# A change to a kernel

A Trainium2 kernel in Tile. Each change is traced through the code before it is run; then its result is given, and at the end why.

## The inputs

From the reference program:

~~~python
D_MODEL = 2048
BATCH = 1
SEQ = 256
DEPTH = 2
GRID_W = 64
MLA_HEADS = 8
Q_LORA = 512
KV_LORA = 512
QK_NOPE = 128
QK_ROPE = 64
V_HEAD = 128
ROPE_THETA = 10000.0
Q_BLOCK = 128
NA_HEADS = 8
NA_HEAD_DIM = 128
NA_KH = 8
NA_KW = 16
D_FF = 4 * D_MODEL
EPS = 1e-6
MLA_W = MLA_HEADS * V_HEAD
NA_W = NA_HEADS * NA_HEAD_DIM
IN_WIDTHS = (Q_LORA, KV_LORA, QK_ROPE, NA_W, NA_W, NA_W, D_MODEL, D_MODEL)
IN_SPLITS = tuple(int(v) for v in np.cumsum(IN_WIDTHS)[:-1])
IN_TOTAL = int(sum(IN_WIDTHS))
kernel_name = "hybrid_mla_natten_sqrelu_encoder"
_drawn_inputs = setup_inputs
def setup_inputs(seed: int = 0) -> dict:
    key = jax.random.key(seed)
    ks = jax.random.split(key, 16)
    f32 = jnp.float32
    def w(k, shape, fan_in):
        return jax.random.normal(k, shape, f32) * fan_in ** -0.5
    def gain(k, shape):
        return 1.0 + 0.01 * jax.random.normal(k, shape, f32)
    return {
        "x": jax.random.normal(ks[0], (BATCH, SEQ, D_MODEL), f32),
        "norm_mix": gain(ks[1], (DEPTH, D_MODEL)),
        "w_in": w(ks[2], (DEPTH, D_MODEL, IN_TOTAL), D_MODEL),
        "norm_qa": gain(ks[3], (DEPTH, Q_LORA)),
        "w_uq": w(ks[4], (DEPTH, Q_LORA, MLA_HEADS * (QK_NOPE + QK_ROPE)), Q_LORA),
        "norm_kva": gain(ks[5], (DEPTH, KV_LORA)),
        "w_ukv": w(ks[6], (DEPTH, KV_LORA, MLA_HEADS * (QK_NOPE + V_HEAD)), KV_LORA),
        "rpb": 0.02 * jax.random.normal(ks[7], (DEPTH, NA_HEADS, 2 * NA_KH - 1, 2 * NA_KW - 1), f32),
        "w_o_mla": w(ks[8], (DEPTH, MLA_W, D_MODEL), MLA_W),
        "w_o_na": w(ks[9], (DEPTH, NA_W, D_MODEL), NA_W),
        "w_out": w(ks[10], (DEPTH, D_MODEL, D_MODEL), D_MODEL),
        "norm_mlp": gain(ks[11], (DEPTH, D_MODEL)),
        "w_ff1": w(ks[12], (DEPTH, D_MODEL, D_FF), D_MODEL),
        "w_ff2": w(ks[13], (DEPTH, D_FF, D_MODEL), D_FF),
        "norm_final": gain(ks[14], (D_MODEL,)),
    }
def setup_inputs(seed=0):
    import zlib
    import numpy as np
    out = dict(_drawn_inputs(seed))
    spreads = {}
    factors = {'norm_mix': 8.0,
     'norm_qa': 8.0,
     'norm_kva': 8.0,
     'rpb': 8.0,
     'norm_mlp': 4.886,
     'norm_final': 5.589}
    for name, (base, spread) in spreads.items():
        noise = np.random.default_rng([zlib.crc32(name.encode()), seed]).standard_normal(out[name].shape)
        drawn = base * np.exp(spread * noise) if base else spread * noise
        out[name] = __import__('jax').numpy.asarray(drawn.astype(out[name].dtype))
    for name, factor in factors.items():
        out[name] = (out[name] * factor).astype(out[name].dtype)
    return out
~~~

## The kernel

This version passes the check below.

~~~python
from contextlib import ExitStack
import concourse.bass as bass
import concourse.tile as tile
from concourse import mybir
from concourse.masks import make_identity
from concourse._compat import with_exitstack
F32 = mybir.dt.float32
F32R = mybir.dt.float32r
AF = mybir.ActivationFunctionType
ALU = mybir.AluOpType
AX = mybir.AxisListType
P = 128
S = 256
D = 2048
DEPTH = 2
LORA = 512
HEADS = 8
NOPE, ROPE, VD = 128, 64, 128
GRID_W = 64
NA_KH, NA_KW = 8, 16
EPS = 1e-6
NEG = -1.0e30
RPB_W = 2 * NA_KW - 1
NC = D // P
C_Q, C_KV, C_KPE, C_QN, C_KN, C_VN, C_GA, C_GB = 0, 512, 1024, 1088, 2112, 3136, 4160, 6208
MLA_SCALE = float((NOPE + ROPE) ** -0.5)
NA_SCALE = float(128 ** -0.5)
G_MIX, G_MLP, G_QA, G_KVA, G_ALL = 0, 2 * NC, 4 * NC, 4 * NC + 8, 4 * NC + 16
NSLOT, SMALL, RBUFS, HBUFS = 44, 8, 3, 4
SPAIRS = (0, 1, 3, 5, 7)
SPACING, LAG1, LAG2 = 6, 13, 3
@with_exitstack
def trunk(ctx: ExitStack, tc: tile.TileContext, x, w_in, w_uq, w_ukv, rpb, w_o_mla, w_o_na,
          w_out, w_ff1, w_ff2, gains, gain_fin, cos, sin, turns, halves, mask, out):
    nc = tc.nc
    const = ctx.enter_context(tc.tile_pool(name="const", bufs=1))
    slots = ctx.enter_context(tc.tile_pool(name="slots", bufs=NSLOT))
    keep = ctx.enter_context(tc.tile_pool(name="keep", bufs=2))
    psum = ctx.enter_context(tc.tile_pool(name="psum", bufs=8, space=bass.MemoryType.PSUM))
    tmp = wpool = None
    hbufs, smalls = HBUFS, SMALL
    def bank():
        return psum.tile([P, 512], F32, tag="bank", name="bank", bufs=8)
    abank = bank
    def pair():
        return slots.tile([P, 512], F32R, tag="slot", name="pair")
    def wide():
        return slots.tile([P, 512], F32, tag="slot", name="wide")
    def small():
        return tmp.tile([P, S], F32, tag="small", name="small", bufs=smalls)
    ident = const.tile([P, P], F32, name="ident")
    make_identity(nc, ident)
    ones = const.tile([P, P], F32, name="ones")
    nc.gpsimd.memset(ones, 1.0)
    mhalf = const.tile([P, 2], F32, name="mhalf")
    nc.gpsimd.memset(mhalf, -0.5)
    g_sb = const.tile([P, G_ALL], F32, name="g_sb")
    nc.scalar.dma_start(g_sb, gains)
    cos_sb = const.tile([P, S], F32, name="cos_sb")
    nc.gpsimd.dma_start(cos_sb, cos)
    sin_sb = const.tile([P, S], F32, name="sin_sb")
    nc.gpsimd.dma_start(sin_sb, sin)
    turn = const.tile([P, P], F32, name="turn")
    nc.gpsimd.dma_start(turn, turns)
    half = const.tile([P, 2], F32, name="half")
    nc.gpsimd.dma_start(half, halves)
    mask_sb = const.tile([P, GRID_W], F32, name="mask_sb")
    nc.gpsimd.dma_start(mask_sb, mask)
    xt = [const.tile([P, D], F32, name=f"xt{t}") for t in range(2)]
    pending, queued, clock = [], [], [0, -100]
    def tick():
        clock[0] += 1
        for i, (ready, gen) in enumerate(pending):
            if ready <= clock[0]:
                advance(i)
                return
        if queued and clock[0] - clock[1] >= SPACING:
            clock[1] = clock[0]
            pending.append((clock[0], queued.pop(0)))
            advance(len(pending) - 1)
    def advance(i):
        gen = pending[i][1]
        lag = next(gen, None)
        if lag is None:
            pending.pop(i)
        else:
            pending[i] = (clock[0] + lag, gen)
    def drain():
        while pending or queued:
            if pending:
                clock[0] = max(clock[0], pending[0][0])
            tick()
    def start(gen, lag):
        pending.append((clock[0] + lag, gen))
    def have(acts, k):
        while acts[k] is None:
            advance(min(range(len(pending)), key=lambda i: pending[i][0]))
        return acts[k]
    def split(dst, src, scale=1.0):
        nc.scalar.activation(dst[:, :S], src, AF.Copy, scale=scale)
        if isinstance(scale, float) and scale == 1.0:
            nc.vector.tensor_tensor(dst[:, S:], src, dst[:, :S].bitcast(F32), op=ALU.subtract)
        else:
            nc.vector.scalar_tensor_tensor(dst[:, S:], src, scale, dst[:, :S].bitcast(F32),
                                           op0=ALU.mult, op1=ALU.subtract)
    def weights(w, nk, c0, n, before=None):
        step = 2 if before else 4
        for k0 in range(0, nk, 2):
            if before:
                before(k0)
            if k0 % step == 0:
                raw = wpool.tile([P, 2048], F32, tag="raw", name="raw", bufs=RBUFS)
                raw = raw[:, :step * n].rearrange("p (k n) -> p k n", n=n)
                nc.sync.dma_start(raw, w[k0 * P:(k0 + step) * P, c0:c0 + n].rearrange("(k p) n -> p k n", p=P))
            hi = wpool.tile([P, 1024], F32R, tag="hi", name="hi", bufs=hbufs)
            lo = wpool.tile([P, 1024], F32R, tag="lo", name="lo", bufs=hbufs)
            hi, lo = (t[:, :2 * n].rearrange("p (k n) -> p k n", n=n) for t in (hi, lo))
            src = raw[:, k0 % step:k0 % step + 2]
            nc.scalar.copy(hi, src)
            nc.vector.tensor_tensor(lo, src, hi.bitcast(F32), op=ALU.subtract)
            yield k0, hi, lo
    def weights_twice(w, nk, c0, n):
        raw = wpool.tile([P, 2048], F32, tag="raw", name="raw", bufs=RBUFS)
        raw = raw[:, :nk * n].rearrange("p (k n) -> p k n", n=n)
        nc.sync.dma_start(raw, w[:nk * P, c0:c0 + n].rearrange("(k p) n -> p k n", p=P))
        for k0 in range(0, nk, 8):
            hi = wpool.tile([P, 1024], F32R, tag="hi", name="hi", bufs=hbufs)
            lo = wpool.tile([P, 1024], F32R, tag="lo", name="lo", bufs=hbufs)
            hi, lo = (t.rearrange("p (k e n) -> p k e n", e=2, n=n) for t in (hi, lo))
            src = raw[:, k0:k0 + 8]
            for e in range(2):
                nc.scalar.copy(hi[:, :, e], src)
                nc.vector.tensor_tensor(lo[:, :, e], src, hi[:, :, e].bitcast(F32), op=ALU.subtract)
            hi, lo = (t.rearrange("p k e n -> p k (e n)") for t in (hi, lo))
            yield k0, hi, lo
    def mm_b(ps, wh, wl, a, first, last):
        nc.tensor.matmul(ps, wh, a, start=first, stop=False)
        nc.tensor.matmul(ps[:, :S], wl, a[:, :S], start=False, stop=last)
    def mm_a(ps, a, t, wh, wl, first, last):
        nc.tensor.matmul(ps, a[:, t * P:(t + 1) * P], wh, start=first, stop=False)
        nc.tensor.matmul(ps, a[:, t * P:(t + 1) * P], wl, start=False, stop=False)
        nc.tensor.matmul(ps, a[:, S + t * P:S + (t + 1) * P], wh, start=False, stop=last)
    def mm_3(ps, ah, al, bh, bl, first, last):
        nc.tensor.matmul(ps, ah, bh, start=first, stop=False)
        nc.tensor.matmul(ps, ah, bl, start=False, stop=False)
        nc.tensor.matmul(ps, al, bh, start=False, stop=last)
    def whole(ps):
        h = small()
        nc.scalar.copy(h, ps[:, S:])
        t = small()
        nc.vector.tensor_tensor(t, ps[:, :S], h, op=ALU.add)
        return t
    def gemm_a(w, c0, acts, evac):
        nk = len(acts)
        ps = [bank() for _ in range(2)]
        for k0, wh, wl in weights(w, nk, c0, 512):
            for t in range(2):
                for k in range(k0, k0 + 2):
                    mm_a(ps[t], have(acts, k), t, wh[:, k - k0], wl[:, k - k0], k == 0, k == nk - 1)
                tick()
        for t in range(2):
            evac(t, ps[t])
    def gemm_b(w, c0, acts, evac, before=None, ahead=None):
        nk = len(acts)
        ps = [bank() for _ in range(4)]
        for k0, wh, wl in weights(w, nk, c0, 512, before):
            for m in range(4):
                ms = slice(m * P, (m + 1) * P)
                for k in range(2):
                    mm_b(ps[m], wh[:, k, ms], wl[:, k, ms], have(acts, k0 + k), k0 + k == 0, k0 + k == nk - 1)
                tick()
        if ahead:
            ahead()
        for m in range(4):
            evac(m, ps[m])
    def rows_of(col):
        dg = [keep.tile([P, P], F32, tag="diag", name="diag", bufs=4) for _ in range(2)]
        for t in range(2):
            nc.vector.tensor_scalar_mul(dg[t], ident, col[:, t:t + 1])
        yield 5
        pb = abank()
        for t in range(2):
            nc.tensor.matmul(pb[:, t * P:(t + 1) * P], ones, dg[t], start=True, stop=True)
        row = keep.tile([P, S], F32, tag="rrow", name="rrow", bufs=4)
        nc.vector.tensor_copy(row, pb[:, :S])
        return row
    def root(v, width, name):
        nc.vector.tensor_scalar(v, v, 1.0 / width, EPS, op0=ALU.mult, op1=ALU.add)
        col = keep.tile([P, 2], F32, tag="rcol", name=name, bufs=6)
        nc.gpsimd.tensor_tensor(col, v, mhalf, op=ALU.pow)
        return col
    class Norm:
        def __init__(self, width):
            self.width, self.acc = width, None
        def add(self, t):
            if self.acc is None:
                self.acc = tmp.tile([P, S], F32, tag="acc", name="acc", bufs=2)
                nc.scalar.activation(self.acc, t, AF.Square)
                return
            sq = small()
            nc.scalar.activation(sq, t, AF.Square)
            nc.gpsimd.tensor_tensor(self.acc, self.acc, sq, op=ALU.add)
        def scales(self):
            ps = abank()
            for t in range(2):
                nc.tensor.matmul(ps[:, 2 * t:2 * t + 2], self.acc[:, t * P:(t + 1) * P], ones[:, :2],
                                 start=True, stop=True)
            v = keep.tile([P, 2], F32, tag="var", name="var", bufs=2)
            nc.vector.tensor_copy(v, ps[:, 0:4:2])
            self.col = root(v, self.width, "col")
            self.row = yield from rows_of(self.col)
    class RowNorm:
        def __init__(self):
            self.sums = keep.tile([P, 2, 4], F32, tag="sums", name="sums", bufs=2)
        def add(self, t, c4):
            junk = keep.tile([P, 512], F32, tag="junk", name="junk", bufs=1)
            nc.scalar.activation(junk, xt[t][:, c4 * 512:(c4 + 1) * 512], AF.Square,
                                 accum_out=self.sums[:, t, c4:c4 + 1])
        def scale(self):
            v = keep.tile([P, 2], F32, tag="var", name="var", bufs=2)
            nc.vector.tensor_reduce(v, self.sums, axis=AX.X, op=ALU.add)
            self.col = root(v, D, "col")
        def scales(self):
            self.scale()
            self.half = keep.tile([P, 2], F32, tag="rcol", name="half", bufs=6)
            nc.vector.tensor_scalar_mul(self.half, self.col, 0.5)
            self.row = yield from rows_of(self.col)
    def operand(f, strassen):
        a11, a21, a12, a22, s1, s2, s3, s4 = (f[:, i] for i in range(8))
        if strassen:
            nc.gpsimd.tensor_tensor(s1, a21, a22, op=ALU.add)
            nc.gpsimd.tensor_tensor(s2, s1, a11, op=ALU.subtract)
            nc.gpsimd.tensor_tensor(s4, a12, s2, op=ALU.subtract)
            nc.gpsimd.tensor_tensor(s3, a21, a11, op=ALU.subtract)
        hi, lo = [], []
        for i in range(0, 8 if strassen else 4, 4):
            src = f[:, i:i + 4].rearrange("p a q -> p (a q)")
            h, lw = pair(), pair()
            nc.scalar.copy(h, src)
            nc.vector.tensor_tensor(lw, src, h.bitcast(F32), op=ALU.subtract)
            hi += [h[:, i * P:(i + 1) * P] for i in range(4)]
            lo += [lw[:, i * P:(i + 1) * P] for i in range(4)]
        return hi, lo
    def turned_pair(src, c, dst, j):
        tp = abank()
        for i in range(2):
            for t in range(2):
                nc.tensor.transpose(tp[:, (2 * i + t) * P:(2 * i + t + 1) * P],
                                    src(t)[:, (2 * c + i) * P:(2 * c + i + 1) * P], ident)
        f = tmp.tile([P, 8, P], F32, tag="f", name="f", bufs=2)
        nc.scalar.activation(f[:, :4].rearrange("p a q -> p (a q)"), tp, AF.Copy, scale=0.5)
        dst[j] = operand(f, j in SPAIRS)
        return
        yield
    def gemm_s(w, c0, acts, evac):
        n = len(acts)
        b = {}
        count = {}
        total = {i: 0 for i in range(1, 9)}
        for j in range(n):
            for i in (range(1, 8) if j in SPAIRS else (2, 3, 4, 4 + 4)):
                total[i] += 3 if j in SPAIRS else 6
        def mm3(i, ah, al, wh, wl):
            if i not in b:
                b[i], count[i] = bank(), 0
            for x, y in ((ah, wh), (ah, wl), (al, wh)):
                count[i] += 1
                nc.tensor.matmul(b[i], x, y, start=count[i] == 1, stop=count[i] == total[i])
        def half(src):
            hi = wpool.tile([P, 1024], F32R, tag="hi", name="hi", bufs=hbufs)[:, :src.shape[-1]]
            lo = wpool.tile([P, 1024], F32R, tag="lo", name="lo", bufs=hbufs)[:, :src.shape[-1]]
            nc.scalar.copy(hi, src)
            nc.vector.tensor_tensor(lo, src, hi.bitcast(F32), op=ALU.subtract)
            return [(hi[:, i:i + 512], lo[:, i:i + 512]) for i in range(0, src.shape[-1], 512)]
        for j in range(n):
            raw = wpool.tile([P, 2048], F32, tag="raw", name="raw", bufs=RBUFS)
            nc.sync.dma_start(raw.rearrange("p (k n) -> p k n", n=1024),
                              w[2 * j * P:(2 * j + 2) * P, c0:c0 + 1024].rearrange("(k p) n -> p k n", p=P))
            if j not in SPAIRS:
                for k in range(2):
                    left, right = half(raw[:, k * 1024:(k + 1) * 1024])
                    ah, al = have(acts, j)
                    for i, t, side in ((2, 0, right), (3, 0, left), (4, 1, right), (8, 1, left)):
                        mm3(i, ah[2 * k + t], al[2 * k + t], *side)
                        if t:
                            tick()
                continue
            b12, b11, b22, b21 = (raw[:, i:i + 512] for i in range(0, 2048, 512))
            t13 = wpool.tile([P, 1024], F32, tag="t", name="t13", bufs=4)
            nc.gpsimd.tensor_tensor(t13.rearrange("p (a n) -> p a n", a=2),
                                    b12.rearrange("p (a n) -> p a n", a=1).to_broadcast([P, 2, 512]),
                                    raw[:, 512:1536].rearrange("p (a n) -> p a n", a=2), op=ALU.subtract)
            t24 = wpool.tile([P, 1024], F32, tag="t", name="t24", bufs=4)
            nc.gpsimd.tensor_tensor(t24[:, :512], b22, t13[:, :512], op=ALU.subtract)
            nc.vector.tensor_tensor(t24[:, 512:], b21, t24[:, :512], op=ALU.subtract)
            w11, w22 = half(raw[:, 512:1536])
            w21, = half(b21)
            w1, w3 = half(t13)
            w2, w4 = half(t24)
            (a11, _, a12, a22, s1, s2, s3, s4), low = have(acts, j)
            (l11, _, l12, l22, r1, r2, r3, r4) = low
            mm3(1, a11, l11, *w11)
            mm3(2, a12, l12, *w21)
            tick()
            mm3(3, s4, r4, *w22)
            mm3(5, s1, r1, *w1)
            tick()
            mm3(7, s3, r3, *w3)
            mm3(6, s2, r2, *w2)
            tick()
            mm3(4, a22, l22, *w4)
        evac(b)
    def turned(src, c4, dst, scale):
        for c in range(0, 4, 2):
            tp = abank()
            for i in range(2):
                for t in range(2):
                    nc.tensor.transpose(tp[:, (2 * i + t) * P:(2 * i + t + 1) * P],
                                        src(t)[:, (c + i) * P:(c + i + 1) * P], ident)
            for i in range(2):
                a = pair()
                split(a, tp[:, i * S:(i + 1) * S], scale(4 * c4 + c + i))
                dst[4 * c4 + c + i] = a
            yield 1
    def turned_x(c4, dst, g0):
        return turned(lambda t: xt[t][:, c4 * 512:(c4 + 1) * 512], c4, dst, lambda c: g_sb[:, g0 + c:g0 + c + 1])
    def normed(norm, src, g):
        a = pair()
        split(a, src, g_sb[:, g:g + 1])
        norm.add(src)
        return a
    def rope(t, put):
        pr = abank()[:, :S]
        nc.tensor.matmul(pr, turn, t, start=True, stop=True)
        u = small()
        nc.vector.tensor_tensor(u, pr, sin_sb, op=ALU.mult)
        nc.vector.tensor_tensor(t, t, cos_sb, op=ALU.mult)
        nc.vector.tensor_tensor(t, t, u, op=ALU.add)
        put(t)
        return
        yield
    def softmax_pv(s, scale, vt, j, put):
        nmx = tmp.tile([P, 2], F32, tag="nmx", name="nmx", bufs=4)
        nc.vector.tensor_reduce(nmx, s, axis=AX.X, op=ALU.max, negate=True)
        if scale != 1.0:
            nms = tmp.tile([P, 2], F32, tag="nmx", name="nms", bufs=4)
            nc.vector.tensor_scalar_mul(nms, nmx, scale)
            nmx = nms
        p = tmp.tile([P, 2, S], F32, tag="sp", name="p", bufs=3)
        sm = tmp.tile([P, 2], F32, tag="sm", name="sm", bufs=4)
        for b in range(2):
            nc.scalar.activation(p[:, b], s[:, b], AF.Exp, bias=nmx[:, b:b + 1], scale=scale,
                                 accum_out=sm[:, b:b + 1])
        inv = tmp.tile([P, 2], F32, tag="inv", name="inv", bufs=4)
        nc.vector.reciprocal(inv, sm)
        for b in range(2):
            nc.vector.tensor_scalar_mul(p[:, b], p[:, b], inv[:, b:b + 1])
        yield LAG1
        pt = abank().rearrange("p (k q) -> p k q", k=2)
        for k in range(2):
            for b in range(2):
                nc.tensor.transpose(pt[:, k, b * P:(b + 1) * P], p[:, b, k * P:(k + 1) * P], ident)
        pp = tmp.tile([P, 2, 512], F32R, tag="pp", name="pp", bufs=2)
        nc.scalar.copy(pp[:, :, :S], pt)
        nc.vector.tensor_tensor(pp[:, :, S:], pt, pp[:, :, :S].bitcast(F32), op=ALU.subtract)
        yield LAG2
        po = abank()[:, :S]
        js = slice(j * P, (j + 1) * P)
        for k in range(2):
            mm_3(po, vt[k][0][:, js], vt[k][1][:, js], pp[:, k, :S], pp[:, k, S:], k == 0, k == 1)
        o = pair()
        split(o, po)
        put(o)
    def values(ps, col, t):
        vh = slots.tile([P, 512], F32R, tag="slot", name="vh")
        vl = slots.tile([P, 512], F32R, tag="slot", name="vl")
        nc.scalar.activation(vh, ps, AF.Copy, scale=col[:, t:t + 1])
        nc.vector.scalar_tensor_tensor(vl, ps, col[:, t:t + 1], vh.bitcast(F32),
                                       op0=ALU.mult, op1=ALU.subtract)
        return vh, vl
    def to_pair(norm, dst):
        def evac(m, ps):
            t = whole(ps)
            nc.vector.tensor_tensor(t, t, norm.row, op=ALU.mult)
            dst[m] = pair()
            split(dst[m], t)
        return evac
    def na_head(l, h, q, k, vt, put):
        mb = tmp.tile([P, 6, GRID_W], F32, tag="mb", name="mb", bufs=2)
        for e in range(2):
            src = rpb[l, h, 5 - e]
            nc.gpsimd.dma_start(
                mb[e * 64:(e + 1) * 64],
                bass.AP(tensor=src.tensor, offset=src.offset + 15,
                        ap=[[RPB_W - 1, GRID_W], [GRID_W * RPB_W, 6], [1, GRID_W]]))
        nc.gpsimd.tensor_tensor(mb, mb, mask_sb.rearrange("p (o k) -> p o k", o=1).to_broadcast(
            [P, 6, GRID_W]), op=ALU.add)
        ps_s = abank().rearrange("p (b k) -> p b k", b=2)
        for b in range(2):
            mm_3(ps_s[:, b], q[:, b * P:(b + 1) * P], q[:, S + b * P:S + (b + 1) * P],
                 k[:, :S], k[:, S:], True, True)
        s = tmp.tile([P, 2, S], F32, tag="sp", name="s", bufs=3)
        for b in range(2):
            nc.vector.scalar_tensor_tensor(
                s[:, b], ps_s[:, b], NA_SCALE, mb[:, 2 - 2 * b:6 - 2 * b].rearrange("p i k -> p (i k)"),
                op0=ALU.mult, op1=ALU.add)
        yield from softmax_pv(s, 1.0, vt, h % 4, put)
    def mla_head(h, qn, qr, kn, ke, vt, put):
        ps_s = abank().rearrange("p (b k) -> p b k", b=2)
        for b in range(2):
            bs, ls = slice(b * P, (b + 1) * P), slice(S + b * P, S + (b + 1) * P)
            mm_3(ps_s[:, b], qn[:, bs], qn[:, ls], kn[:, :S], kn[:, S:], True, False)
            mm_3(ps_s[:, b], qr[0][:, bs], qr[0][:, ls], ke[:, :S], ke[:, S:], False, True)
        yield from softmax_pv(ps_s, MLA_SCALE, vt, h % 2, put)
    def key_pe(ke):
        def put(t):
            for e in range(2):
                ke[e] = pair()
                split(ke[e], t, half[:, e:e + 1])
        return put
    def query_pe(qr):
        def put(t):
            qr[0] = pair()
            split(qr[0], t)
        return put
    def setter(dst, h):
        def put(o):
            dst[h] = o
        return put
    norm = RowNorm()
    xg = [None] * NC
    def load(c4):
        for t in range(2):
            queue = nc.sync if c4 == 0 else nc.scalar
            queue.dma_start(xt[t][:, c4 * 512:(c4 + 1) * 512], x[t * P:(t + 1) * P, c4 * 512:(c4 + 1) * 512])
    def enter(k0):
        if k0 == 0:
            load(0)
        if 2 <= k0 <= 6:
            load(k0 // 2)
        if k0 % 4 == 0:
            enter.gen = turned_x(k0 // 4, xg, G_MIX)
            for t in range(2):
                norm.add(t, k0 // 4)
        next(enter.gen)
    for l in range(DEPTH):
        half_a = ExitStack()
        hbufs, smalls = HBUFS, SMALL
        wpool = half_a.enter_context(tc.tile_pool(name="wpool", bufs=4, reuse_waits="tile"))
        tmp = half_a.enter_context(tc.tile_pool(name="tmp", bufs=2, reuse_waits="tile"))
        wi = w_in[l]
        mix = norm
        def scaled(mix=mix, first=l == 0):
            if first:
                start(mix.scales(), 0)
            if not hasattr(mix, "row"):
                drain()
        att_na, ke = [None] * HEADS, [None] * 2
        for g in range(2):
            qn, kn = [None] * 4, [None] * 4
            gemm_b(wi, C_QN + g * 512, xg, to_pair(mix, qn), enter if l == g == 0 else None,
                   scaled if g == 0 else None)
            gemm_b(wi, C_KN + g * 512, xg, to_pair(mix, kn))
            ps = [bank() for _ in range(2)]
            for k0, wh, wl in weights(wi, NC, C_VN + g * 512, 512):
                for t in range(2):
                    for k in range(k0, k0 + 2):
                        mm_a(ps[t], xg[k], t, wh[:, k - k0], wl[:, k - k0], k == 0, k == NC - 1)
                    tick()
                    tick()
            vt = [values(ps[t], mix.col, t) for t in range(2)]
            for j in range(4):
                h = g * 4 + j
                queued.append(na_head(l, h, qn[j], kn[j], vt, setter(att_na, h)))
        nq, nkv = Norm(LORA), Norm(LORA)
        cq, ckv = [None] * 4, [None] * 4
        def latent(dst, n, g0):
            def evac(m, ps):
                t = whole(ps)
                nc.vector.tensor_tensor(t, t, mix.row, op=ALU.mult)
                dst[m] = normed(n, t, g0 + m)
            return evac
        gemm_b(wi, C_Q, xg, latent(cq, nq, G_QA + 4 * l))
        start(nq.scales(), 10)
        gemm_b(wi, C_KV, xg, latent(ckv, nkv, G_KVA + 4 * l))
        start(nkv.scales(), 10)
        ps = bank()
        for k0, wh, wl in weights_twice(wi, NC, C_KPE, ROPE):
            for k in range(8):
                mm_b(ps, wh[:, k], wl[:, k], xg[k0 + k], k0 + k == 0, k0 + k == NC - 1)
        t = whole(ps)
        nc.vector.tensor_tensor(t, t, mix.row, op=ALU.mult)
        start(rope(t, key_pe(ke)), 4)
        part = {}
        def gate(th):
            def evac(t, ps):
                th[t] = tmp.tile([P, 512], F32, tag="th", name="th", bufs=4)
                nc.scalar.activation(th[t], ps, AF.Tanh, scale=mix.half[:, t:t + 1])
            return evac
        for c4 in range(4):
            th = [None] * 2
            def merge(t, ps):
                part[t, c4] = wide()
                nc.vector.scalar_tensor_tensor(part[t, c4], th[t], 1.0, ps, op0=ALU.add, op1=ALU.mult)
            gemm_a(wi, C_GB + c4 * 512, xg, gate(th))
            if c4 == 0:
                drain()
            gemm_a(w_o_na[l], c4 * 512, att_na, merge)
        att = [None] * HEADS
        for g in range(4):
            qn, kn, qr = [None] * 2, [None] * 2, [None]
            wk = [(wh[:, k], wl[:, k]) for _, wh, wl in weights(w_uq[l], 4, g * 384, 384) for k in range(2)]
            ps = bank()
            for k in range(4):
                mm_b(ps, wk[k][0][:, 2 * NOPE:], wk[k][1][:, 2 * NOPE:], cq[k], k == 0, k == 3)
            tick()
            t = whole(ps)
            nc.vector.tensor_tensor(t, t, nq.row, op=ALU.mult)
            start(rope(t, query_pe(qr)), 3)
            for m in range(2):
                ps = bank()
                ms = slice(m * NOPE, (m + 1) * NOPE)
                for k in range(4):
                    mm_b(ps, wk[k][0][:, ms], wk[k][1][:, ms], cq[k], k == 0, k == 3)
                    if k % 2:
                        tick()
                to_pair(nq, qn)(m, ps)
            wk = [(wh[:, k], wl[:, k]) for _, wh, wl in weights(w_ukv[l], 4, g * 512, 512) for k in range(2)]
            for m in range(2):
                ps = bank()
                ms = slice(m * 256, m * 256 + NOPE)
                for k in range(4):
                    mm_b(ps, wk[k][0][:, ms], wk[k][1][:, ms], ckv[k], k == 0, k == 3)
                    if k % 2:
                        tick()
                to_pair(nkv, kn)(m, ps)
            vv = lambda w: w.rearrange("p (h x) -> p h x", x=NOPE + VD)[:, :, NOPE:]
            vt = []
            for t in range(2):
                ps = bank()[:, :2 * VD]
                for k in range(4):
                    mm_a(ps, ckv[k], t, vv(wk[k][0]), vv(wk[k][1]), k == 0, k == 3)
                    if k % 2:
                        tick()
                v = pair()
                split(v, ps, nkv.col[:, t:t + 1])
                vt.append((v[:, :S], v[:, S:]))
            for j in range(2):
                h = g * 2 + j
                queued.append(mla_head(h, qn[j], qr, kn[j], ke[j], vt, setter(att, h)))
        mg = [None] * (NC // 2)
        for c4 in range(4):
            th = [None] * 2
            def merge(t, ps):
                m = part[t, c4]
                nc.vector.scalar_tensor_tensor(th[t], th[t], 1.0, ps, op0=ALU.add, op1=ALU.mult)
                nc.vector.tensor_tensor(m, m, th[t], op=ALU.add)
            gemm_a(wi, C_GA + c4 * 512, xg, gate(th))
            if c4 == 0:
                drain()
            gemm_a(w_o_mla[l], c4 * 512, att, merge)
        drain()
        half_a.close()
        last = l == DEPTH - 1
        half_b = ExitStack()
        hbufs, smalls = 5, 3
        wpool = half_b.enter_context(tc.tile_pool(name="wpool2", bufs=4, reuse_waits="tile"))
        tmp = half_b.enter_context(tc.tile_pool(name="tmp2", bufs=2, reuse_waits="tile"))
        for c4 in range(4):
            for c in range(2):
                start(turned_pair(lambda t, c4=c4: part[t, c4], c, mg, 2 * c4 + c), 0)
        def residual(g, n=None, then=None):
            def evac(b):
                x11, x12, x21, x22 = (xt[t][:, g * 1024 + 512 * side:g * 1024 + 512 * side + 512]
                                      for t, side in ((0, 1), (0, 0), (1, 1), (1, 0)))
                p1, u2, u3, u4 = (tmp.tile([P, 512], F32, tag="u", name="u", bufs=4) for _ in range(4))
                nc.scalar.copy(p1, b[1])
                nc.vector.tensor_tensor(x11, x11, b[2], op=ALU.add)
                nc.gpsimd.tensor_tensor(x11, x11, p1, op=ALU.add)
                nc.vector.tensor_tensor(x12, x12, b[3], op=ALU.add)
                nc.vector.tensor_tensor(x22, x22, b[8], op=ALU.add)
                nc.vector.tensor_tensor(x22, x22, b[5], op=ALU.add)
                nc.vector.tensor_tensor(u2, p1, b[6], op=ALU.add)
                nc.vector.tensor_tensor(u4, u2, b[5], op=ALU.add)
                nc.vector.tensor_tensor(u3, u2, b[7], op=ALU.add)
                nc.gpsimd.tensor_tensor(x12, x12, u4, op=ALU.add)
                nc.vector.tensor_tensor(x21, x21, b[4], op=ALU.add)
                nc.gpsimd.tensor_tensor(x22, x22, u3, op=ALU.add)
                nc.gpsimd.tensor_tensor(x21, x21, u3, op=ALU.add)
                for c4 in (2 * g, 2 * g + 1):
                    for t in range(2):
                        if n is not None:
                            n.add(t, c4)
                    if then is not None:
                        start(then(c4), 4)
            return evac
        mlp = RowNorm()
        xg = [None] * NC
        for g in range(2):
            gemm_s(w_out[l], g * 1024, mg,
                   residual(g, mlp, lambda c4, xg=xg: turned_x(c4, xg, G_MLP + l * NC)))
        def scaled_mlp():
            start(mlp.scales(), 0)
            while not hasattr(mlp, "row"):
                advance(len(pending) - 1)
        norm = RowNorm()
        nxt = [None] * NC
        NB = 4
        for b in range(NB):
            hid = [None] * (NC // 2)
            def relu2(m, ps, c4):
                if m % 2 == 0:
                    relu2.f = tmp.tile([P, 8, P], F32, tag="f", name="f", bufs=2)
                h = small()
                nc.scalar.copy(h, ps[:, S:])
                t = small()
                nc.vector.tensor_tensor(t, ps[:, :S], h, op=ALU.add)
                nc.vector.scalar_tensor_tensor(t, t, 0.0, mlp.row, op0=ALU.max, op1=ALU.mult)
                nc.scalar.activation(relu2.f[:, 2 * (m % 2):2 * (m % 2) + 2].rearrange("p a q -> p (a q)"), t, AF.Square)
                if m % 2:
                    j = 2 * c4 + m // 2
                    hid[j] = operand(relu2.f, j in SPAIRS)
            for c4 in range(4):
                gemm_b(w_ff1[l], b * D + c4 * 512, xg, lambda m, ps, c4=c4: relu2(m, ps, c4),
                       None, scaled_mlp if b == c4 == 0 else None)
            for g in range(2):
                if b < NB - 1:
                    ev = residual(g)
                elif last:
                    ev = residual(g, norm)
                else:
                    ev = residual(g, norm, lambda c4, nxt=nxt: turned_x(c4, nxt, G_MIX + (l + 1) * NC))
                gemm_s(w_ff2[l][b * D:(b + 1) * D, :], g * 1024, hid, ev)
            if last and b == NB - 2:
                gfin = [wide() for _ in range(4)]
                for c4 in range(4):
                    nc.gpsimd.dma_start(gfin[c4], gain_fin[:, c4 * 512:(c4 + 1) * 512].to_broadcast([P, 512]))
        xg = nxt
        if not last:
            start(norm.scales(), 10)
            while pending:
                drain()
        half_b.close()
    drain()
    norm.scale()
    for c4 in range(4):
        for t in range(2):
            cs = slice(c4 * 512, (c4 + 1) * 512)
            o = wide()
            nc.vector.scalar_tensor_tensor(o, xt[t][:, cs], norm.col[:, t:t + 1], gfin[c4],
                                           op0=ALU.mult, op1=ALU.mult)
            nc.sync.dma_start(out[t * P:(t + 1) * P, cs], o)
def _constants():
    import numpy as np
    inv = np.float32(1.0) / np.power(10000.0, np.arange(0, ROPE, 2) / ROPE).astype(np.float32)
    ang = (np.arange(S, dtype=np.float32)[:, None] * inv[None, :]).astype(np.float64)
    cos, sin = np.cos(ang).T, np.sin(ang).T
    cos = np.tile(cos, (4, 1)).astype(np.float32)
    sin = np.tile(np.concatenate([-sin, sin]), (2, 1)).astype(np.float32)
    p = np.arange(P)
    turns = (p[:, None] == (p ^ 32)[None, :]).astype(np.float32)
    halves = np.stack([p < 64, p >= 64], axis=1).astype(np.float32)
    c = np.arange(GRID_W)
    start = np.clip(c - NA_KW // 2, 0, GRID_W - NA_KW)[:, None]
    ok = (c[None, :] >= start) & (c[None, :] < start + NA_KW)
    mask = np.where(ok, 0.0, NEG).astype(np.float32)
    return {"cos": cos, "sin": sin, "turns": turns, "halves": halves, "mask": np.concatenate([mask, mask])}
def kernel(x, norm_mix, w_in, norm_qa, w_uq, norm_kva, w_ukv, rpb, w_o_mla, w_o_na, w_out,
           norm_mlp, w_ff1, w_ff2, norm_final):
    import numpy as np
    import concourse.bacc as bacc
    from concourse.bass_utils import run_bass_kernel_spmd
    cols = lambda a: np.asarray(a).reshape(-1, P).T
    gains = np.ascontiguousarray(np.concatenate(
        [cols(a) for a in (norm_mix, norm_mlp, norm_qa, norm_kva)], axis=1))
    rpb = np.asarray(rpb)
    rpb = np.broadcast_to(rpb[:, :, :, None, :], rpb.shape[:3] + (GRID_W, RPB_W))
    ins = {
        "x": np.ascontiguousarray(np.asarray(x).reshape(S, D)), "w_in": w_in, "w_uq": w_uq,
        "w_ukv": w_ukv, "rpb": rpb, "w_o_mla": w_o_mla, "w_o_na": w_o_na, "w_out": w_out,
        "w_ff1": w_ff1, "w_ff2": w_ff2, "gains": gains,
        "gain_fin": np.asarray(norm_final).reshape(1, D), **_constants(),
    }
    w_uq = np.asarray(w_uq).reshape(DEPTH, LORA, HEADS // 2, 2, NOPE + ROPE)
    ins["w_uq"] = np.concatenate([w_uq[..., :NOPE].reshape(DEPTH, LORA, HEADS // 2, 2 * NOPE),
                                  w_uq[..., NOPE:].reshape(DEPTH, LORA, HEADS // 2, 2 * ROPE)],
                                 axis=-1).reshape(DEPTH, LORA, HEADS * (NOPE + ROPE))
    nc = bacc.Bacc("TRN2", target_bir_lowering=False, num_devices=1, dynamic_dma_scratch_size=8192)
    arrays, args = {}, []
    for name, a in ins.items():
        a = np.ascontiguousarray(a)
        arrays[f"in_{name}"] = a
        args.append(nc.dram_tensor(f"in_{name}", a.shape, mybir.dt.from_np(a.dtype), kind="ExternalInput").ap())
    args.append(nc.dram_tensor("out_0", (S, D), F32, kind="ExternalOutput").ap())
    with tile.TileContext(nc, schedule_with_timeline_sim=True) as tc:
        trunk(tc, *args)
    r = run_bass_kernel_spmd(nc, [arrays], core_ids=[0])
    return np.asarray(r.results[0]["out_0"]).reshape(1, S, D)
~~~

## The check

Each version is built for the chip and then run in the instruction-level simulator with its race detector on. The run must end, and the outputs must be finite and agree with the reference within bounds. A version can fail by a data race, a semaphore race, a deadlock, NaN or inf, wrong values, a read of memory that it has not written, or a refusal by the build. The simulator fills memory that was never written with NaN and refuses most reads of bytes that still belong to an earlier tile. Tile gives a tile its slot at its first write; tiles of one tag take their slots in the order in which the code first writes them, while other ready work may be reordered; a deadlock over slots is found when the kernel is built. The race detector takes semaphore waits and drains, with what follows from them, as order. Queue order serves between TensorE's matmuls and transposes, except in the row-tile case below; on another engine it does not order a compute instruction's write after an earlier compute instruction's read, whatever the distance. It also counts as data races, when nothing orders them, two engines on one PSUM bank and 32-partition quadrant, reads included; two matmuls from different row tiles of one tiling mode into one bank and quadrant; and two Pool instructions in which different Q7 cores both read or both write the same 16 partitions, the cores being counted from each operand's start partition. A wait on an engine's compute instruction covers its earlier compute instructions. Most reads of SBUF or PSUM bytes last written under another tensor's name are refused, padding included.

## Change 1, to the kernel above

~~~diff
--- before.py
+++ after.py
@@ -27,7 +27,7 @@
 NA_SCALE = float(128 ** -0.5)
 G_MIX, G_MLP, G_QA, G_KVA, G_ALL = 0, 2 * NC, 4 * NC, 4 * NC + 8, 4 * NC + 16
 NSLOT, SMALL, RBUFS, HBUFS = 44, 8, 3, 4
-SPAIRS = (0, 1, 3, 5, 7)
+SPAIRS = (0, 3, 6)
 SPACING, LAG1, LAG2 = 6, 13, 3
 @with_exitstack
 def trunk(ctx: ExitStack, tc: tile.TileContext, x, w_in, w_uq, w_ukv, rpb, w_o_mla, w_o_na,
@@ -112,6 +112,15 @@
                 raw = wpool.tile([P, 2048], F32, tag="raw", name="raw", bufs=RBUFS)
                 raw = raw[:, :step * n].rearrange("p (k n) -> p k n", n=n)
                 nc.sync.dma_start(raw, w[k0 * P:(k0 + step) * P, c0:c0 + n].rearrange("(k p) n -> p k n", p=P))
+            if hbufs == 3:
+                if k0 % 4 == 0:
+                    his = wpool.tile([P, 2048], F32R, tag="hi", name="hi", bufs=hbufs)
+                    los = wpool.tile([P, 2048], F32R, tag="lo", name="lo", bufs=hbufs)
+                    his, los = (t[:, :4 * n].rearrange("p (k n) -> p k n", n=n) for t in (his, los))
+                    nc.scalar.copy(his, raw)
+                    nc.vector.tensor_tensor(los, raw, his.bitcast(F32), op=ALU.subtract)
+                yield k0, his[:, k0 % 4:k0 % 4 + 2], los[:, k0 % 4:k0 % 4 + 2]
+                continue
             hi = wpool.tile([P, 1024], F32R, tag="hi", name="hi", bufs=hbufs)
             lo = wpool.tile([P, 1024], F32R, tag="lo", name="lo", bufs=hbufs)
             hi, lo = (t[:, :2 * n].rearrange("p (k n) -> p k n", n=n) for t in (hi, lo))
@@ -199,7 +208,7 @@
                 return
             sq = small()
             nc.scalar.activation(sq, t, AF.Square)
-            nc.gpsimd.tensor_tensor(self.acc, self.acc, sq, op=ALU.add)
+            nc.vector.tensor_tensor(self.acc, self.acc, sq, op=ALU.add)
         def scales(self):
             ps = abank()
             for t in range(2):
@@ -228,10 +237,10 @@
     def operand(f, strassen):
         a11, a21, a12, a22, s1, s2, s3, s4 = (f[:, i] for i in range(8))
         if strassen:
-            nc.gpsimd.tensor_tensor(s1, a21, a22, op=ALU.add)
-            nc.gpsimd.tensor_tensor(s2, s1, a11, op=ALU.subtract)
-            nc.gpsimd.tensor_tensor(s4, a12, s2, op=ALU.subtract)
-            nc.gpsimd.tensor_tensor(s3, a21, a11, op=ALU.subtract)
+            nc.vector.tensor_tensor(s1, a21, a22, op=ALU.add)
+            nc.vector.tensor_tensor(s2, s1, a11, op=ALU.subtract)
+            nc.vector.tensor_tensor(s4, a12, s2, op=ALU.subtract)
+            nc.vector.tensor_tensor(s3, a21, a11, op=ALU.subtract)
         hi, lo = [], []
         for i in range(0, 8 if strassen else 4, 4):
             src = f[:, i:i + 4].rearrange("p a q -> p (a q)")
@@ -266,9 +275,9 @@
             for x, y in ((ah, wh), (ah, wl), (al, wh)):
                 count[i] += 1
                 nc.tensor.matmul(b[i], x, y, start=count[i] == 1, stop=count[i] == total[i])
-        def half(src):
-            hi = wpool.tile([P, 1024], F32R, tag="hi", name="hi", bufs=hbufs)[:, :src.shape[-1]]
-            lo = wpool.tile([P, 1024], F32R, tag="lo", name="lo", bufs=hbufs)[:, :src.shape[-1]]
+        def parts(src):
+            hi = wpool.tile([P, 2048], F32R, tag="hi", name="hi", bufs=3)[:, :src.shape[-1]]
+            lo = wpool.tile([P, 2048], F32R, tag="lo", name="lo", bufs=3)[:, :src.shape[-1]]
             nc.scalar.copy(hi, src)
             nc.vector.tensor_tensor(lo, src, hi.bitcast(F32), op=ALU.subtract)
             return [(hi[:, i:i + 512], lo[:, i:i + 512]) for i in range(0, src.shape[-1], 512)]
@@ -277,8 +286,9 @@
             nc.sync.dma_start(raw.rearrange("p (k n) -> p k n", n=1024),
                               w[2 * j * P:(2 * j + 2) * P, c0:c0 + 1024].rearrange("(k p) n -> p k n", p=P))
             if j not in SPAIRS:
+                ws = parts(raw)
                 for k in range(2):
-                    left, right = half(raw[:, k * 1024:(k + 1) * 1024])
+                    left, right = ws[2 * k:2 * k + 2]
                     ah, al = have(acts, j)
                     for i, t, side in ((2, 0, right), (3, 0, left), (4, 1, right), (8, 1, left)):
                         mm3(i, ah[2 * k + t], al[2 * k + t], *side)
@@ -286,17 +296,14 @@
                             tick()
                 continue
             b12, b11, b22, b21 = (raw[:, i:i + 512] for i in range(0, 2048, 512))
-            t13 = wpool.tile([P, 1024], F32, tag="t", name="t13", bufs=4)
-            nc.gpsimd.tensor_tensor(t13.rearrange("p (a n) -> p a n", a=2),
-                                    b12.rearrange("p (a n) -> p a n", a=1).to_broadcast([P, 2, 512]),
+            ts = wpool.tile([P, 4, 512], F32, tag="t", name="t", bufs=2)
+            t1, t3, t2, t4 = (ts[:, i] for i in range(4))
+            nc.vector.tensor_tensor(ts[:, :2], b12.rearrange("p (a n) -> p a n", a=1).to_broadcast([P, 2, 512]),
                                     raw[:, 512:1536].rearrange("p (a n) -> p a n", a=2), op=ALU.subtract)
-            t24 = wpool.tile([P, 1024], F32, tag="t", name="t24", bufs=4)
-            nc.gpsimd.tensor_tensor(t24[:, :512], b22, t13[:, :512], op=ALU.subtract)
-            nc.vector.tensor_tensor(t24[:, 512:], b21, t24[:, :512], op=ALU.subtract)
-            w11, w22 = half(raw[:, 512:1536])
-            w21, = half(b21)
-            w1, w3 = half(t13)
-            w2, w4 = half(t24)
+            nc.vector.tensor_tensor(t2, b22, t1, op=ALU.subtract)
+            nc.vector.tensor_tensor(t4, b21, t2, op=ALU.subtract)
+            w11, w22, w21 = parts(raw[:, 512:])
+            w1, w3, w2, w4 = parts(ts.rearrange("p a n -> p (a n)"))
             (a11, _, a12, a22, s1, s2, s3, s4), low = have(acts, j)
             (l11, _, l12, l22, r1, r2, r3, r4) = low
             mm3(1, a11, l11, *w11)
@@ -563,30 +570,35 @@
         half_a.close()
         last = l == DEPTH - 1
         half_b = ExitStack()
-        hbufs, smalls = 5, 3
+        hbufs, smalls = 3, 3
         wpool = half_b.enter_context(tc.tile_pool(name="wpool2", bufs=4, reuse_waits="tile"))
         tmp = half_b.enter_context(tc.tile_pool(name="tmp2", bufs=2, reuse_waits="tile"))
         for c4 in range(4):
             for c in range(2):
                 start(turned_pair(lambda t, c4=c4: part[t, c4], c, mg, 2 * c4 + c), 0)
         def residual(g, n=None, then=None):
+            def put(x, u):
+                if n is None:
+                    nc.gpsimd.dma_start(x, u, accum_op=ALU.add)
+                else:
+                    nc.vector.tensor_tensor(x, x, u, op=ALU.add)
             def evac(b):
                 x11, x12, x21, x22 = (xt[t][:, g * 1024 + 512 * side:g * 1024 + 512 * side + 512]
                                       for t, side in ((0, 1), (0, 0), (1, 1), (1, 0)))
-                p1, u2, u3, u4 = (tmp.tile([P, 512], F32, tag="u", name="u", bufs=4) for _ in range(4))
+                p1, u2, u3, u4 = (wide() for _ in range(4))
                 nc.scalar.copy(p1, b[1])
                 nc.vector.tensor_tensor(x11, x11, b[2], op=ALU.add)
-                nc.gpsimd.tensor_tensor(x11, x11, p1, op=ALU.add)
+                put(x11, p1)
                 nc.vector.tensor_tensor(x12, x12, b[3], op=ALU.add)
                 nc.vector.tensor_tensor(x22, x22, b[8], op=ALU.add)
                 nc.vector.tensor_tensor(x22, x22, b[5], op=ALU.add)
                 nc.vector.tensor_tensor(u2, p1, b[6], op=ALU.add)
                 nc.vector.tensor_tensor(u4, u2, b[5], op=ALU.add)
                 nc.vector.tensor_tensor(u3, u2, b[7], op=ALU.add)
-                nc.gpsimd.tensor_tensor(x12, x12, u4, op=ALU.add)
+                put(x12, u4)
                 nc.vector.tensor_tensor(x21, x21, b[4], op=ALU.add)
-                nc.gpsimd.tensor_tensor(x22, x22, u3, op=ALU.add)
-                nc.gpsimd.tensor_tensor(x21, x21, u3, op=ALU.add)
+                put(x22, u3)
+                put(x21, u3)
                 for c4 in (2 * g, 2 * g + 1):
                     for t in range(2):
                         if n is not None:
@@ -623,6 +635,10 @@
             for c4 in range(4):
                 gemm_b(w_ff1[l], b * D + c4 * 512, xg, lambda m, ps, c4=c4: relu2(m, ps, c4),
                        None, scaled_mlp if b == c4 == 0 else None)
+            if last and b == NB - 1:
+                gfin = [wide() for _ in range(4)]
+                for c4 in range(4):
+                    nc.gpsimd.dma_start(gfin[c4], gain_fin[:, c4 * 512:(c4 + 1) * 512].to_broadcast([P, 512]))
             for g in range(2):
                 if b < NB - 1:
                     ev = residual(g)
@@ -631,10 +647,6 @@
                 else:
                     ev = residual(g, norm, lambda c4, nxt=nxt: turned_x(c4, nxt, G_MIX + (l + 1) * NC))
                 gemm_s(w_ff2[l][b * D:(b + 1) * D, :], g * 1024, hid, ev)
-            if last and b == NB - 2:
-                gfin = [wide() for _ in range(4)]
-                for c4 in range(4):
-                    nc.gpsimd.dma_start(gfin[c4], gain_fin[:, c4 * 512:(c4 + 1) * 512].to_broadcast([P, 512]))
         xg = nxt
         if not last:
             start(norm.scales(), 10)
~~~

### Trace

1. The hunks, in order.
- `SPAIRS` becomes (0, 3, 6): it touches `total`, `operand`, and the number of `pair()` tiles in `mg` and `hid`.
- `weights`: for `hbufs == 3`, [P,2048] `hi`/`lo` tiles, four K-chunks at once.
- `Norm.add` and the `operand` sums move from Pool to VectorE.
- `half` becomes `parts`: [P,2048] tiles, `bufs=3`, called once per plain j and twice per Strassen j.
- `t13`/`t24` merge into `ts` [P,4,512], tag "t", `bufs=2`, on VectorE.
- half_b `hbufs` goes 5 to 3.
- `put`: an accumulating GpSimd DMA when `n is None`, else a VectorE add.
- `p1, u2, u3, u4` move from tag "u" to `wide()`, tag "slot", 44 slots.
- The `gfin` load moves to b == 3, before both `gemm_s` calls.

2. `SPAIRS`. In `total`, banks 2, 3, 4 get 3·3 + 5·6 = 39, bank 8 gets 30, and banks 1, 5, 6, 7 get 9. The `mm3` calls agree: a plain j issues 2 k × 3 to each of 2, 3, 4, 8. All eight `b[i]` exist once j = 1 has run. At j = 0, `have(acts, 0)` advances only pending[0]. At j = 1, three ticks have advanced `turned_pair` 1 to 3, as in a (0, 1, ...) start. `turned_pair` takes `abank()` while `b[i]` are held, so the order of first writes matters. j = 0 writes b1, b2, tick (tp1), b3, b5, tick (tp2), b7, b6, tick (tp3), b4. At j = 1, k = 0: b2, b3, b4, tick (tp4), then b8.

3. Do banks run out before all `tp` are written? After j = 0, seven banks are held to the end of the gemm. At j = 1, tp4 takes the eighth bank and frees it after the ScalarE copy into `f`. Then b8 is first written, and eight banks are held until `evac`. The tick after b8 advances tp5, which needs a ninth bank.

4. How did the passing code avoid this? With j = 0 and j = 1 both Strassen, b8 first appears at j = 2. `have` runs tp0. The ticks at j = 0 run tp1 to tp3, and those at j = 1 run tp4 to tp6. At j = 2, k = 0, the tick after i = 4 (t = 1) runs tp7, and only then is b8 written. So all eight transposes finish exactly before the eighth bank is taken. The leading (0, 1) of the old tuple is what supplied that.

5. Checking `tick` for the new tuple. All eight generators were started with ready = clock. `tick` advances the first ready entry and returns. `turned_pair` returns before its `yield`, so `next` gives None and the entry is popped. Each tick therefore runs one whole `turned_pair`. In the plain branch, `if t: tick()` follows i = 4 and i = 8. The code order of "bank" tiles in the first `gemm_s(w_out[l], 0, mg, ...)` is: tp0, b1, b2, tp1, b3, b5, tp2, b7, b6, tp3, b4, tp4, b8, tp5, tp6, tp7. The tp5 write follows b8's first write.

6. Can tp5 get a bank? The tag has `bufs=8`, and b1 to b8 are all live. They are released only after the `evac(b)` reads. Bank 1 is read by `nc.scalar.copy(p1, b[1])` after its last matmul, at j = 6. Banks 5, 6, 7 also end at j = 6, and banks 2, 3, 4, 8 end at j = 7.
The j = 6 matmuls need `mg[6]`, which comes from tp6. tp6 is first written after tp5, and it needs a bank too. The j = 5 matmuls into b2, b3, b4, b8 need `mg[5]` from tp5.
So b1, b5, b6, b7 wait on tp6, and b2, b3, b4, b8 wait on tp5 and tp7. Reordering of ready work cannot help, because first writes within one tag keep code order: b8 takes its slot before tp5 does. No bank can be released, and the cycle is closed. This is a deadlock over PSUM slots in layer 0, found at build.

7. SBUF space in half_b, per partition, could refuse the build first.
- Old `wpool2`: raw 3×8 = 24 KiB, hi 5×4 + lo 5×4 = 40, t 4×4 = 16, total 80. Old `tmp2`: f 2×4 = 8, u 4×2 = 8, small 3×1 = 3, total 19. Sum 99.
- New `wpool2`: 24 + 24 + 24 + 2×8 = 88. New `tmp2`: 11. Sum 99.
The two sums are equal, so the space demand is unchanged.

8. `weights` with `hbufs == 3` serves only `w_ff1`, where `before` is None, so step = 4 and `raw` is [P,4,512]. At k0 = 0, `his`/`los` are fully written and slices 0:2 are yielded. k0 = 2 yields 2:4 from the same tiles, and k0 = 14 uses the tiles written at 12. `bufs=hbufs` is 3, matching `parts`. half_a keeps 4 and takes the old path.

9. `parts`. `raw` holds k0 columns 0:1024, then k1, so `ws[2k:2k+2]` equals the old left and right. `raw[:, 512:]` is b11, b22, b21, matching `w11, w22, w21`. `ts` order is t1, t3, t2, t4, matching `w1, w3, w2, w4`; `ts[:, :2]` is the old `t13`, and t2, t4 are the old `t24`. Every slice returned was written. A Strassen j holds two hi and two lo tiles out of three each.

10. The slot tag with `wide()` temporaries. `hid` now takes 3×4 + 5×2 = 22 slots, down from 26. At the FF2 `evac`, `xg` 16 + `hid` 22 + 4 gives 42. With `gfin` in the last block, `xg` has had its last read in `gemm_b`: 22 + 4 + 4 = 30. In layer 0, b = 3, `nxt` grows to 16 as `xg` is already free: 22 + 16 + 4 = 42. At the `gfin` write `xg` is releasable. All counts stay within 44.

11. The accumulating DMA. The Trainium skill, DMA: Bandwidth & Descriptors, states that accumulate is SWDGE only, and `nc.gpsimd.dma_start` meets that. Both operands are SBUF float32, with no cast. The same page warns that an accumulate beside another access of the same bytes loses writes. Each of x11, x12, x22, x21 gets one DMA after its VectorE adds, and these are tracked tile accesses on `xt` that Tile orders with semaphores. The engine moves in `Norm.add` and `operand` use SBUF operands from partition 0, which is legal on VectorE.

12. Weighing. Steps 7 to 11 close. Step 6 is certain on every schedule, since it follows from the first-write order of tag "bank" and `bufs=8`, and it is met when the kernel is built, before any race or value check. The forecast is a deadlock: tp5 waits for a bank that the eight accumulators cannot release without `mg[5]` and `mg[6]`.

Verdict before the run: it deadlocks (chance of passing: 4 in 100).

### Result

The version deadlocked.

~~~text
DeadlockException: Deadlock detected!
Tile bank_4990 (needed by I-4991, InstMatmult from kernel.py::257) is waiting for a slot of tag 'bank' (without tag= or offset=, a tile's tag is its name) of pool 'psum' (bufs=8); all of that tag's slots are held by bank_4891, bank_4895, bank_4910, bank_4914, bank_4929, bank_4933, bank_4956, bank_4986.
Tile raw_5364 (needed by I-5365, InstDMACopy from kernel.py::286) is waiting for a slot of tag 'raw' (without tag= or offset=, a tile's tag is its name) of pool 'wpool2' (bufs=3); all of that tag's slots are held by raw_5203, raw_5258, raw_5300.
Tile hi_5205 (needed by I-5207, InstTensorCopy from kernel.py::281) is waiting for a slot of tag 'hi' (without tag= or offset=, a tile's tag is its name) of pool 'wpool2' (bufs=3); all of that tag's slots are held by hi_5140, hi_5174, hi_5178.
If the tiles on a line above must be live at the same time, raise bufs= for their tag or give some of them another tag.
  line 707, in kernel: with tile.TileContext(nc, schedule_with_timeline_sim=True) as tc:
~~~

## Trying a fix

Steps 3 to 6 hold. The first message line is that cycle: `bank_4990`, the transpose tile of step 5's tp5, waits while bank_4891 to bank_4986 hold all `bufs=8`. The `raw` and `hi` lines are weights queued behind it. A second leading Strassen pair delays `b[8]` past tp7.

~~~diff
--- before.py
+++ after.py
@@ -28,5 +28,5 @@
 G_MIX, G_MLP, G_QA, G_KVA, G_ALL = 0, 2 * NC, 4 * NC, 4 * NC + 8, 4 * NC + 16
 NSLOT, SMALL, RBUFS, HBUFS = 44, 8, 3, 4
-SPAIRS = (0, 3, 6)
+SPAIRS = (0, 1, 4)
 SPACING, LAG1, LAG2 = 6, 13, 3
 @with_exitstack
~~~

`have` runs tp0, the ticks of j = 0 and j = 1 run tp1 to tp6, and the first tick of j = 2 runs tp7 before `b[8]`. Three Strassen pairs keep 22 operand slots and the 42 peak. In the next gemm one transpose follows `b[8]`, but the add of `b[2]` frees a bank without needing `p1`, so `wide()` closes no cycle. The accumulating DMA remains the untested risk. Chance of passing: 85 in 100.

The patched version passed the check.

The run confirms that leading with two Strassen pairs removes the slot deadlock, with the accumulating DMA and the other hunks in place; the patched version was not run on a chip. The patch cures the fault for the check. It adds no wait and keeps three pairs, giving up only positions 3 and 6. `gemm_s` itself still does not guard the order, and no hunk was tested alone.

## Why change 1 failed

The rule comes from the code, the message and the check's terms: tag "bank" has `bufs=8`, and its tiles take slots in code order. A temporary tile that the loop's own inputs need has to be written before the eighth accumulator, because `b[1]` to `b[8]` stay held until `evac(b)`.

In the passing kernel, two leading Strassen steps gave 1 + 3 + 3 + 1 = 8 transposes before `b[8]`.

The Trainium skill, PSUM — Partial Sum Buffer, gives eight 2 KiB banks per partition, and each of these tiles fills one.

On a chip. The build stops while the instructions are being ordered, so no program exists and nothing reaches a chip.

The trace in hindsight. Steps 5 and 6 decided it, and they hold: the first-write order puts tp5 after b8. Step 11 says that Tile orders the accumulating DMA against the other accesses of `xt`; the failing build stopped before any run could test that. The patched version keeps `evac` as the change wrote it, with each DMA after the VectorE adds on its quarter, and passes. It also keeps `parts`, the `wide()` temporaries and three Strassen pairs. That supports steps 7 to 11 for the simulator only. The trace named no second fault, and the run showed none.

To carry over. When a change alters the order in which a loop takes long-lived PSUM accumulators that fill all eight banks, list the first writes of the tag by hand. Check that every temporary bank producing the loop's own inputs is written before the eighth accumulator.
